# A change to a kernel

A Trainium2 kernel in raw Bass for eight cores. Each change is traced through the code before it is run; then its result is given, and at the end why.

## The inputs

From the reference program:

~~~python
D_MODEL = 2048
BATCH = 16
SEQ = 2048
DEPTH = 1
DEC_BATCH = 8
DEC_SEQ = 16
PAST_LEN = 1024
CHUNK = 64
Q_BLOCK = 128
H_A = 8
DH_A = 64
DK_A = 2 * DH_A
DV_A = 128
H_B = 8
DH_B = 128
N_PREV_CHUNKS = 8
BAND_PAST = N_PREV_CHUNKS * CHUNK
BAND_LEN = BAND_PAST + CHUNK
MAX_REL = 128
H_C = 4
DH_C = 256
N_MEM = 256
N_BRANCH = 3
W_A = H_A * DV_A
W_B = H_B * DH_B
W_C = H_C * DH_C
D_FF = ((8 * D_MODEL + 3 * 256 - 1) // (3 * 256)) * 256
IN_SIZES = [H_A * DK_A, H_A * DK_A, W_A, W_B, W_B, W_B, W_C, N_BRANCH * D_MODEL]
N_IN = sum(IN_SIZES)
SPLIT_IDX = [int(i) for i in np.cumsum(IN_SIZES)[:-1]]
EPS = 1e-6
NEG_INF = -1e30
kernel_name = "gated_hybrid_streaming_encoder_step"
def setup_inputs(seed: int = 0) -> dict:
    key = jax.random.key(seed)
    ks = iter(jax.random.split(key, 48))
    nrm = lambda shape, scale: scale * jax.random.normal(next(ks), shape, jnp.float32)
    gain = lambda n: 1.0 + nrm((DEPTH, n), 0.05)
    lb = min(BAND_PAST, PAST_LEN)
    return {
        "x_prompt": nrm((BATCH, SEQ, D_MODEL), 1.0),
        "x_sample": nrm((DEC_BATCH, DEC_SEQ, D_MODEL), 1.0),
        "cache_a_k": nrm((DEPTH, DEC_BATCH, PAST_LEN, H_A, DK_A), 1.0),
        "cache_a_v": nrm((DEPTH, DEC_BATCH, PAST_LEN, H_A, DV_A), 1.0),
        "cache_b_k": nrm((DEPTH, DEC_BATCH, lb, H_B, DH_B), 1.0),
        "cache_b_v": nrm((DEPTH, DEC_BATCH, lb, H_B, DH_B), 1.0),
        "cache_mem_k": nrm((DEPTH, DEC_BATCH, N_MEM, H_C, DH_C), 1.0),
        "cache_mem_v": nrm((DEPTH, DEC_BATCH, N_MEM, H_C, DH_C), 1.0),
        "mem_prompt": nrm((BATCH, N_MEM, D_MODEL), 1.0),
        "norm_mix_pre": gain(D_MODEL),
        "norm_mix_post": gain(D_MODEL),
        "norm_mem": gain(D_MODEL),
        "w_in": nrm((DEPTH, D_MODEL, N_IN), D_MODEL ** -0.5),
        "b_gate": nrm((DEPTH, N_BRANCH * D_MODEL), 0.1),
        "lambda_q1": nrm((DEPTH, DH_A), 0.1),
        "lambda_k1": nrm((DEPTH, DH_A), 0.1),
        "lambda_q2": nrm((DEPTH, DH_A), 0.1),
        "lambda_k2": nrm((DEPTH, DH_A), 0.1),
        "subln_a": gain(DV_A),
        "rel_bias_b": nrm((DEPTH, H_B, 2 * MAX_REL + 1), 0.1),
        "w_mem_kv": nrm((DEPTH, D_MODEL, 2 * W_C), D_MODEL ** -0.5),
        "w_br_a": nrm((DEPTH, W_A, D_MODEL), W_A ** -0.5),
        "w_br_b": nrm((DEPTH, W_B, D_MODEL), W_B ** -0.5),
        "w_br_c": nrm((DEPTH, W_C, D_MODEL), W_C ** -0.5),
        "w_out": nrm((DEPTH, D_MODEL, D_MODEL), D_MODEL ** -0.5),
        "norm_ffn_pre": gain(D_MODEL),
        "norm_ffn_post": gain(D_MODEL),
        "w_ffn_in": nrm((DEPTH, D_MODEL, 2 * D_FF), D_MODEL ** -0.5),
        "w_ffn_out": nrm((DEPTH, D_FF, D_MODEL), D_FF ** -0.5),
    }
~~~

## The kernel

This version passes the check below. Parts that the changes do not touch are left out, as marked.

~~~python
import math
import contextlib
import numpy as np
import concourse.bass as bass
import concourse.mybir as mybir
import concourse.bacc as bacc
from concourse.bass_utils import run_bass_kernel_spmd
F32 = mybir.dt.float32
BF16 = mybir.dt.bfloat16
AF = mybir.ActivationFunctionType
ALU = mybir.AluOpType
AXX = mybir.AxisListType.X
NCORES = 8
D = 2048
SEQ = 2048
T = 512
PAST = 1024
NS = 16
# ... lines 19 to 26 left out
class U(dict):
# ... lines 28 to 33 left out
    def up(self, by=1):
        self.n += by
        return (self.h, self.n)
# ... lines 37 to 43 left out
        self.free = free
        self.full = None
def host_consts():
# ... lines 47 to 60 left out
    return dict(c_TA=TA, c_TB=TB, c_ident=ident, c_J=J)
def build():
# ... lines 63 to 69 left out
    xp = din("xp", [2, SEQ, D])
    xs = din("xs", [NS, D])
# ... lines 72 to 77 left out
    memp = din("memp", [2, 256, D])
    w_in = din("w_in", [D, 13312])
    w_mem = din("w_mem", [D, D])
    w_br = [din("w_br%d" % i, [1024, D]) for i in range(3)]
    w_out = din("w_out", [D, D])
    w_fi = din("w_fi", [D, 2 * DFF])
    w_fo = din("w_fo", [DFF, D])
# ... lines 85 to 87 left out
    g_mpost = din("g_mpost", [1, D])
    g_fpost = din("g_fpost", [1, D])
# ... lines 90 to 97 left out
    yp = dout("yp", [2, SEQ, D])
    ys = dout("ys", [NS, D])
# ... lines 100 to 121 left out
    x1s = dint("x1s", [8, 5, 128, D], F32)
# ... lines 123 to 129 left out
    st = contextlib.ExitStack()
    with st:
        ps = st.enter_context(nc.psum_tensor("ps", [128, 8, 512], F32))
        cols = st.enter_context(nc.sbuf_tensor("cols", [128, 288], F32))
        ARENA = 211456
        arena = st.enter_context(nc.sbuf_tensor("arena", [128, ARENA // 2], BF16))
# ... lines 136 to 142 left out
            def get(self, n, dt):
                nb = (n * (4 if dt == F32 else 2) + 63) // 64 * 64
                a = self.off
                self.off += nb
                assert self.off <= self.end, "overflow %d > %d" % (self.off, self.end)
                return V(a, n, dt)
# ... lines 149 to 162 left out
        SP_ = [c1.get(SEQ, F32) for _ in range(2)]
        aT = [c1.get(2048, BF16) for _ in range(2)]
        osb = [c1.get(512, BF16) for _ in range(2)]
# ... lines 166 to 168 left out
        yt = [c1b.get(D, F32) for _ in range(5)]
        gbc = c1b.get(D, F32)
# ... lines 171 to 181 left out
        xt = [c3.get(D, F32) for _ in range(2)]
        xnb = c3.get(D, BF16)
        pad_ = c3.get(22 * NT - 10240, BF16)
        c3a = Carver(R3, c3.off)
        P = [c3a.get(2048, BF16) for _ in range(3)]
        TA = c3a.get(SEQ + 128, F32)
        osf = c3a.get(512, F32)
# ... lines 189 to 194 left out
        mTs.append(V(R3 + 16384 + 32 * NT, 16 * NT, BF16).rearrange("p (c t) -> p c t", t=NT))
# ... lines 196 to 198 left out
        xnb2 = V(256, D, BF16)
# ... lines 200 to 209 left out
        C_JS, C_QS = 160, 196
        def col(c, n=1, rows=128):
            return cols[0:rows, c:c + n]
# ... lines 213 to 218 left out
        def sem(name):
            return Count(st.enter_context(nc.semaphore(name)))
# ... lines 221 to 244 left out
        p_done = sem("p_done")
# ... lines 246 to 274 left out
        G = dict(banks=list(range(8)), later=[], ep=[], jobctr=0, now=0.0, hold=set(), busy=set(), pace=[], pace_at=0.0, pace_us=20.0)
# ... lines 276 to 278 left out
        def put(kind, **kw):
            u = U(k=kind, **kw)
            plan.append(u)
            return u
        def evs(*e):
            return [x for x in e if x is not None]
# ... lines 285 to 290 left out
        def grp():
# ... lines 292 to 297 left out
            return Grp(v, 1, evs(bank_free[v]))
        def grp2():
# ... lines 300 to 307 left out
            return Grp(v, 2, evs(bank_free[v], bank_free[v + 1]))
        def fixed(bank, span):
            return Grp(bank, span, evs(*[bank_free[bank + i] for i in range(span)]))
# ... lines 311 to 319 left out
        def later(us, fn):
            G["later"].append((G["now"] + us, fn))
# ... lines 322 to 367 left out
        def ffn_keys():
            o = []
            for half in range(2):
                for pr in range(11):
                    o += [("WFI", 0, half * 11 + pr), ("WFI", 1, half * 11 + pr)]
                for nb in range(8):
                    o += [("WFO", half * 2, nb), ("WFO", half * 2 + 1, nb)]
# ... lines 375 to 383 left out
        W = dict(order=weight_order(), free=[0, 1, 2, 3], next=0, slot={}, cur=0, cast=set(), ring=[],
                 rel=[None] * 4, sto=[None] * 4)
        def pool_turn(done):
            W["ring"].append(done)
            return W["ring"][-4] if len(W["ring"]) > 3 else None
        def wpump():
            while W["free"] and W["next"] < len(W["order"]):
# ... lines 391 to 399 left out
                free = evs(W["rel"][i], W["sto"][i])
# ... lines 401 to 420 left out
        def wrel(h):
            W["rel"][h[0]] = mm_done.now()
            W["free"].append(h[0])
# ... lines 424 to 430 left out
        X = dict(xb=None, xn=xnb)
        def norm_tile(src, rows, ready, dsts, gcol0, xi=None, dfree=()):
# ... lines 433 to 442 left out
            for half in range(2):
                g = grp()
                put("norm_tp", half=half, rows=rows, g=g, xn=v.xn, src=xn)
                close(g)
                e = emptied(g)
                put("norm_out", half=half, rows=rows, g=g, dst=dsts[half], gcol=gcol0 + half * 8, dfree=list(dfree))
# ... lines 449 to 451 left out
        def half_dsts(dst, col0, rows):
            return [dst[:, half * 8:half * 8 + 8, col0:col0 + rows] for half in range(2)]
        def norm_seq(items, gcol0, dfree=()):
            xis = []
            def load(i):
                src, rows, dst, col0 = items[i]
                xi = rr("x", 2)
                ev = x_loaded[xi].up(16)
                xis.append((xi, ev))
                put("xload", dst=xt[xi][0:rows, :], src=src, xi=xi, free=slot_free.get(("x", xi), []), made=[])
            load(0)
            yield
            for i, (src, rows, dst, col0) in enumerate(items):
                if i + 1 < len(items):
                    load(i + 1)
# ... lines 467 to 469 left out
        def block_norm(b):
# ... lines 471 to 473 left out
            if b == SB:
                items.append((xs, NS, slot, T))
            yield from norm_seq(items, C_GPRE, evs(stored.get(("hT", b - 1))) if s else [])
# ... lines 477 to 484 left out
        def nat(src, tt0, rows, w, wev, dst, g, sready, nk=16, k0=0, ncol=256, first=True, last=True):
            for a in range(0, nk, 8):
                n = min(8, nk - a)
                u = put("mm_nat", src=src, t0=tt0, rows=rows, w=w, dst=dst, k0=k0, a=a, n=n, nk=nk, ncol=ncol,
                    start=first and a == 0, stop=last and a + n == nk,
                    free=g.free if first and a == 0 else [], wev=wev if a == 0 else None,
                    sready=sready[k0 + a:k0 + a + n] if len(sready) > 1 else (sready if a == 0 else []))
                if last and a + n == nk and G.get("closes") is g:
# ... lines 493 to 495 left out
        def tform(w, c, nk, src, sk0, sample, sready, ncolw=256):
# ... lines 497 to 504 left out
        def k_transpose(si, sg, cast, npos, stores, rows=128, dropping="sg"):
            g = grp()
            nt = npos // rows
            put("k_tp", src=sg, g=g, nt=nt, rows=rows, cast=cast)
# ... lines 509 to 531 left out
        def fstore(fi, o, f, made, cast):
            def st_():
                ev = f_stored[fi].up(16)
                put("f_store", dst=o, src=f, fi=fi, made=made)
                drop("sf", fi, evs(ev, cast))
# ... lines 537 to 543 left out
        def kv_nat(kind, h0, b, w):
# ... lines 545 to 547 left out
            si, sfree = lease("sg", 4)
            sg = stgb[si].rearrange("p (h t d) -> p h t d", h=2, d=128)
            made = None
            for tq in range(2):
# ... lines 552 to 557 left out
                if f32out:
                    fi, ff = lease("sf", 3)
                    f = stgf[fi]
                    e, made = kv_out(g, ps[:, g.bank, :], f, ff, (dsts, f.rearrange("p (t h d) -> p t h d", t=2, d=128)),
                                     sfree)
# ... lines 563 to 567 left out
                else:
                    put("copy_out", g=g, src=ps[:, g.bank, :].rearrange("p (t h d) -> p t h d", t=2, d=128), dst=dsts,
                        free=sfree, scale=None)
# ... lines 571 to 583 left out
        def kv_sample(kind, h0, w):
            src = hTr[SB % 4]
            si, sfree = lease("sg", 4)
# ... lines 587 to 592 left out
            e, made = kv_out(g, ps[0:NS, g.bank, 0:256], f[0:NS, 0:256], ff,
                             (sg[0:NS, :, 0, :], f[0:NS, 0:256].rearrange("p (h d) -> p h d", d=128)), sfree)
# ... lines 595 to 608 left out
        def kT_direct(h0, b, w):
# ... lines 610 to 612 left out
            for c in range(2):
                g, o = yield from tform(w, c, 16, hTr[b % 4], 0, False, [hready[b]])
                put("copy_out", g=g, src=o, dst=kt3[:, c, :], free=free, scale=None)
                made = emptied(g)
            later(2, lambda: kt_store(ki, kt3, made, k_dests("B", s, h0, j * T, 512, j)))
        def q_proj(t, b, w):
# ... lines 619 to 621 left out
            for c in range(2):
                g, o = yield from tform(w, c, 16, hTr[b % 4], 0, sample, [hready[b]])
                qi, free = lease("qs", 3)
                qs = qst[qi]
                put("copy_out", g=g, src=o, dst=fit(qs, sample), free=free,
                    scale=(0.125, None, None, 128.0 ** -0.5, None, None, 1.0 / 16.0)[t // 4])
                made = emptied(g)
                def st_(c=c, qs=qs, qi=qi, made=made):
                    jobs = [(s, pos, 0, T, j)]
                    if sample:
                        jobs.append((2, PAST, T, NS, 2))
                    for (s_, p_, a, n, j_) in jobs:
                        if t < 4:
                            h = t * 2 + c
                            parts = [(qTA[s_, h, :, p_:p_ + n], qs[:, a:a + n])]
                            key = ("qA", s_, h, j_)
                        elif t < 16:
                            h = (t - 12) * 2 + c
                            parts = [(qTB[s_, h, :, p_:p_ + n], qs[:, a:a + n])]
                            key = ("qB", s_, h, j_)
                        else:
                            parts = [(qTC[s_, t - 24, :, c, p_:p_ + n], qs[:, a:a + n])]
# ... lines 644 to 648 left out
                    drop("qs", qi, [ev])
# ... lines 650 to 676 left out
        def memproj():
            for nb in range(8):
# ... lines 679 to 681 left out
                si, sfree = lease("sg", 4)
                sgf = stgb[si]
                sg = sgf.rearrange("p (s m d) -> p s m d", s=2, d=256)
                for s in range(2):
# ... lines 686 to 692 left out
                    e, made = kv_out(g, ps[:, g.bank, :], f, ff, (sg[:, s], f.rearrange("p (m d) -> p m d", d=256)), sfree)
# ... lines 694 to 707 left out
        def mem_transpose(si, sg, cast, ss, hc, dropping="sg"):
# ... lines 709 to 758 left out
                            src=src[r0:r0 + 512, (h0 + hh) * 128:(h0 + hh + 1) * 128].rearrange("(t p) d -> p t d", p=128),
                            si=si, free=free, turn=turn)
                    yield
                    yield
                    k_transpose(si, sg, ev, 512, k_dests(br, 2, h0, j * 512, 512, j), dropping="sc")
                    yield
        JOBS = dict(A=16, B=16, C=8, sA=1, sB=1, sC=1)
        kvfree = [[], []]
# ... lines 767 to 773 stand in the diff
            f, s, h = head
            sl = kvslot[slot]
            ev = None
            if f[-1] == "C":
                n0, n = (0, SEQ) if f == "C" else (PAST, NS)
                parts = [(sl[:, 0:2 * n].rearrange("p (c t) -> p c t", c=2), qTC[s, h, :, :, n0:n0 + n]),
                         (sl[:, 4096:4608], mkT[s, h]), (sl[:, 4608:5120], mvS[s, h])]
                made = st_of(("mk", s, h), ("mv", s, h), *[("qC", s, h, j, c) for j in (range(4) if s < 2 else (2,)) for c in range(2)])
# ... lines 782 to 803 left out
        class Job:
            def __init__(self, head, i, slot):
# ... lines 806 to 811 left out
                qt = 8 if self.sample and self.br != "C" else i
                self.qt = qt
                self.k0 = max(0, qt - 4) if self.br == "B" else 0
                self.nk = 2 if self.br == "C" else qt + 1 - self.k0
                self.n = 256 if self.br == "C" else (self.nk - 1) * 128 + self.rows
                self.krow = [128] * (self.nk - 1) + [self.rows if self.br != "C" else 128]
                self.st = C_JS + A["j"] % 6 * 6
                A["j"] += 1
                self.nq = 1 if self.sample or self.br == "C" else 4
                self.jq = 0 if self.nq == 1 else i % 4
                self.w = dict(A=1.8 + 3.6 * self.n / 1024, B=3.0, C=2.4)[self.br] if not self.sample else 3.0
        def pair():
            v = 2 + A["pair"] % 2 * 2
            A["pair"] += 1
            return Grp(v, 2, evs(bank_free[v], bank_free[v + 1]))
        def score_parts(job):
            br = job.br
            if br == "C":
                def part():
                    g = pair()
                    put("score", job=job, g=g, m=0, a=0, w=256, kv=job.kv)
                    close(g)
                    nt = 1 if job.sample else 2
                    mx = col(job.st, nt, job.rows)
                    src = ps[0:job.rows, g.bank, 0:256 * nt].rearrange("p (t k) -> p t k", k=256)
                    put("rowmax", g=g, src=src, dst=mx)
                    ev = mx_done.up()
                    pi = A["p"] % 2
                    A["p"] += 1
                    job.p = [pi]
                    put("soft", job=job, jobs=[(P[pi][0:job.rows, t * 256:(t + 1) * 256], src[:, t, :], 1.0, col(job.st + t, 1, job.rows),
                                       job.quad["D"] + t) for t in range(nt)], made=ev, free=pfree[pi], sem=bank_empty[g.bank])
                    job.pdone = [emptied(g)]
                return [part]
# ... lines 846 to 848 left out
            for m in range(maps):
                for a in range(0, n, 1024):
                    def part(m=m, a=a):
                        w = min(1024, n - a)
                        g = pair()
                        put("score", job=job, g=g, m=m, a=a, w=w, kv=job.kv)
                        close(g)
                        if a == 0:
                            job.sb = A["r"] % 2
                            A["r"] += 1
                        sb = SP_[job.sb]
# ... lines 860 to 865 left out
                        mx = job.st + 2 * m + a // 1024
                        put("bias", g=g, dst=sb[0:rows, a:a + w], src=ps[0:rows, g.bank:g.bank + 2, :].rearrange("p b t -> p (b t)")[:, 0:w],
                            bias=bias, init=3.0e38 if a == 0 else col(mx - 1, 1, rows), mx=col(mx, 1, rows),
                            loaded=loaded, free=evs(sfree[job.sb]) if a == 0 else [job.mxev])
                        job.mxev = emptied(g)
                        if br == "A":
                            A["ta"] = [job.mxev]
                        else:
                            A["tb"] = [job.mxev]
                        if a + w == n:
                            if m == 0:
                                pi = A["p"] % 2
                                A["p"] += 1
                                job.p, job.pdone = [pi], []
# ... lines 880 to 891 stand in the diff
            put("combine", job=job, p1=P[job.p[0]][0:job.rows, 0:job.n], p2=P[2][0:job.rows, 0:job.n],
                d1=col(job.quad["D"] + job.jq, 1, job.rows), d2=col(job.st + 4, 1, job.rows), c=col(job.st + 5, 1, job.rows),
                made=job.pdone)
            job.pdone = [comb_done.up()]
            pfree[2] = [job.pdone[0]]
        def transposes(job):
            nt = 2 * (1 if job.sample else 2) if job.br == "C" else job.nk
            chunks = []
            job.at = A["a"] % 2
            A["a"] += 1
            job.atev = []
            for a in range(0, nt, 8):
                def chunk(a=a):
                    m = min(8, nt - a)
                    g = grp()
                    put("p_tp", job=job, src=P[job.p[0]], g=g, a=a, m=m, made=job.pdone)
                    pfree[job.p[0]] = [close(g)]
                    r = job.rows
                    src = psb(g.bank, 1024).rearrange("p (t q) -> p t q", q=128)[:, 0:m, 0:r]
# ... lines 911 to 919 stand in the diff
        def values(job):
            put("pv", job=job, made=job.atev, free=evs(A["o"]) if job.jq == 0 else [])
            ev = mm_done.up()
            atfree[job.at] = ev
            job.quad["full"] = ev
            if job.closes_head:
                kvfree[job.slot] = [ev]
        def quad_fns(job):
            q = job.quad
            rows, br = job.rows, job.br
            nt = job.jq + 1
            width = 128 * nt if br != "C" else 256 * (1 if job.sample else 2)
            D = lambda n: cols[0:rows, q["D"]:q["D"] + n]
            X4 = lambda k, n: cols[0:rows, q["D"] + 4 * k:q["D"] + 4 * k + n]
            nd = nt if br != "C" else (1 if job.sample else 2)
            oi = A["q"] % 2
            A["q"] += 1
            def q1():
                A["o"] = o_read.up()
                put("o_copy", o_read=A["o"], src=ps[0:rows, 7, 0:width], dst=osf[0:rows, 0:width], full=q["full"], free=evs(A["osf"], A.get("ss")),
                    squares=[(osf[0:rows, t * 128:(t + 1) * 128], junk[0:rows, t * 128:(t + 1) * 128], cols[0:rows, q["D"] + 4 + t:q["D"] + 5 + t])
                             for t in range(nt)] if br == "A" else [])
                q["copied"] = A["o"]
                q["ss"] = A["o"]
                if br == "A":
                    q["ss"] = A["ss"] = ss_done.up()
            def qs():
                if br == "A":
                    put("o_sum", D=D(nd), ss=X4(1, nd), t=X4(2, nd), sums=q["ss"])
# ... lines 949 to 951 left out
            def q2():
                ob = osb[oi][0:rows, 0:width]
                wd = width // nd
                put("o_scale", br=br, D=D(nd), r=X4(3, nd), copied=q["copied"], rstd=q.get("rstd"),
                    dst=ob.rearrange("p (t d) -> p t d", d=wd), src=osf[0:rows, 0:width].rearrange("p (t d) -> p t d", d=wd),
                    nd=nd, wd=wd, rows=rows, free=evs(A["osb"][oi]))
                q["osev"] = os_done.up()
                A["osf"] = q["osev"]
            def q3():
                g = grp()
                put("o_tp", src=osb[oi], rows=rows, nb=width // 128, g=g, made=q["osev"], br=br)
                A["osb"][oi] = close(g)
                ti, free = lease("ost", 4)
                if br == "C":
# ... lines 966 to 968 left out
                else:
                    r = rows * nt
# ... lines 971 to 973 left out
                a = T if job.sample else (job.i // 4 * 4 * 128 if br != "C" else job.i * 256) % T
                bb = SB if job.sample else 4 * job.s + (job.i // 4 if br != "C" else job.i // 2)
                ch, nch = dict(A=(job.h, 1), B=(8 + job.h, 1), C=(16 + 2 * job.h, 2))[br]
                o = oTs[bb].rearrange("p (c t) -> p c t", t=NT)[:, ch:ch + nch, a:a + r]
                def st_():
                    ev = ost_stored[ti].up(16)
                    put("o_store", dst=o, src=dst if br == "C" else dst.unsqueeze(1), oi=ti, made=made)
# ... lines 981 to 984 left out
            return [q1, qs, q2, q3]
        def make_jobs(s):
            heads = []
            for h in range(8):
                heads += [("A", s, h), ("B", s, h)]
                if h % 2:
                    heads.append(("C", s, h // 2))
            if s == 0:
                for h in range(8):
                    heads += [("sA", 2, h), ("sB", 2, h)]
                    if h % 2:
                        heads.append(("sC", 2, h // 2))
            jobs = []
            for x, head in enumerate(heads):
                for i in range(JOBS[head[0]]):
                    job = Job(head, i, x % 2)
                    job.hx = x
                    job.opens_head = i == 0
                    job.closes_head = i == JOBS[head[0]] - 1
                    if job.jq == 0:
                        quad = dict(D=C_QS + A.get("quad", 0) % 5 * 16)
                        A["quad"] = A.get("quad", 0) + 1
                    job.quad = quad
                    job.closes_quad = job.nq == 1 or job.jq == 3
                    jobs.append(job)
            return heads, jobs
        def attend(s, dense, total):
            heads, jobs = make_jobs(s)
            per = total / sum(j.w for j in jobs)
            live = [True]
            due = []
# ... lines 1016 to 1018 left out
            def pull(c):
                credit[0] += c
                while live[0] and credit[0] > 0:
                    d = next(dense, None)
                    if d is None:
                        live[0] = False
                        break
                    tick(d)
                    credit[0] -= d
                if not live[0]:
                    tick(c)
                for x in list(due):
                    x[0] -= 1
                    if x[0] <= 0:
                        due.remove(x)
                        x[1]()
            def load(x):
                if x < len(heads):
                    kvs[x] = head_load(heads[x], x % 2)
            def load_bias(x):
                f, s_, h = heads[x]
                if f[-1] == "A":
                    bias[x] = ta_loaded.up(16)
                    put("bias_load", dst=TA, src=c_TA[h], sem=ta_loaded, free=A["ta"], made=[])
                elif f[-1] == "B":
                    bias[x] = tb_loaded.up(16)
                    put("bias_load", dst=TB[:, 384:640], src=tbs[h], sem=tb_loaded, free=A["tb"], made=stored["tb"])
            load(0)
            load(1)
            load_bias(0)
            load_bias(1)
            n = len(jobs)
            def begin(x):
                job = jobs[x]
                if job.opens_head and job.hx > 0:
                    nxt = job.hx + 1
                    if nxt < len(heads):
                        load_bias(nxt)
                parts = score_parts(job)
                def first():
                    job.kv = kvs[job.hx]
# ... lines 1060 to 1102 stand in the diff
        P2 = dict(hT=None, oT=None, mTread=[[], []], m2read=[[], []], m2ev=[None, None], h2free=[], yfree=[[] for _ in range(5)], yready=[[] for _ in range(5)],
                  gbcread=None, sigfree=[[], []], macc=[None, None], uTread=[], uTev=[None] * 22, mTev=[[None] * 16, [None] * 16], hTread=[])
        def load_h(b):
            n = NT if b == SB else T
            v = lambda ap: ap.rearrange("p (c t) -> p c t", t=NT)[:, :, 0:n]
            P2["hT"] = hT_loaded.up(16)
            put("h_load", dst=v(hT_f), src=v(hTs[b]), free=P2["hTread"], made=stored["hT", b])
        def load_o(b):
# ... lines 1111 to 1117 left out
            for i in range(3):
                P2["oT"].append(oT_loaded[i].up(16))
                put("o_load", dst=v(oT_f)[:, i * 8:(i + 1) * 8, 0:n], src=v(oTs[b])[:, i * 8:(i + 1) * 8, 0:n], i=i,
                    free=P2["hTread"], made=[ev for k in keys[i] for ev in stored[k]])
        def merge(b, nps):
# ... lines 1123 to 1125 left out
            for np_ in nps:
                for br in range(3):
                    h1 = wget("WMg", np_, br)
                    h2 = wget("WMb", np_, br)
                    for cc in range(2):
# ... lines 1131 to 1134 left out
                        put("gate", g=g, src=og, dst=sg, bias=col(C_BG + br * 16 + n), free=P2["sigfree"][si])
# ... lines 1136 to 1138 left out
                        u = put("branch", g=g, src=ob, sg=sg, ac=ac, br=br, made=made, prev=P2["macc"][cc],
# ... lines 1140 to 1160 left out
        def outproj(b):
            ms = ORD.index(b) % 2
            mT = mTs[ms]
            for nbp in range(4):
                hs = [wget("WO", 2 * nbp + i) for i in range(2)]
                for tt, rows in tiles(b):
# ... lines 1167 to 1173 left out
                    P2["yready"][tt].append(emptied(g))
# ... lines 1175 to 1188 left out
        def post_norm(b, first):
            gb = gbc_loaded.up(16)
            put("gbc_load", src=(g_mpost if first else g_fpost).partition_broadcast(128), free=evs(P2["gbcread"]))
            tl = tiles(b)
            xis = []
            def load(i):
                tt, rows = tl[i]
                xi = rr("x", 2)
                ev = x_loaded[xi].up(16)
                xis.append((xi, ev))
                put("xload", dst=xt[xi][0:rows, :], src=xrows(b, tt, rows) if first else x1s[b, tt, 0:rows, :], xi=xi,
                    free=slot_free.get(("x", xi), []), made=[] if first else [stored["x1", b, tt]])
            load(0)
            yield
            for i, (tt, rows) in enumerate(tl):
                y = yt[tt][0:rows, :]
                if i + 1 < len(tl):
                    load(i + 1)
# ... lines 1207 to 1217 left out
                def st_(tt=tt, rows=rows, y=y, ev=ev):
# ... lines 1219 to 1221 left out
                    P2["yfree"][tt].append(sv)
# ... lines 1223 to 1231 left out
                P2["yfree"][tt].append(xn_done.now())
# ... lines 1233 to 1244 left out
        def ffn(b):
            sample = b == SB
            m2T = m2Ts[b % 2]
            for half in range(2):
                for pr in range(11):
                    wa = wget("WFI", 0, half * 11 + pr)
                    wb = wget("WFI", 1, half * 11 + pr)
# ... lines 1252 to 1265 left out
                if half == 1:
# ... lines 1267 to 1269 left out
                for nb in range(8):
                    h2 = [wget("WFO", half * 2 + q, nb) for q in range(2)]
                    for tt, rows in tiles(b):
# ... lines 1273 to 1279 left out
                        if half == 0:
# ... lines 1281 to 1323 left out
        def setup2():
# ... lines 1325 to 1342 left out
            for i in range(16):
# ... lines 1344 to 1347 left out
                put("tb", i=i, h=h, d=d, g=g, loaded=hks[i], masks=mk, lam=ll, free=stored.get(("tbw", i - 4)))
                G["hk", i] = close(g)
                e = emptied(g)
                A["tb"] = [e]
# ... lines 1352 to 1354 left out
            stored["tb"] = [stored["tbw", i] for i in range(12, 16)]
# ... lines 1356 to 1368 left out
        def program():
# ... lines 1370 to 1382 left out
            for i in range(2):
                kvfree[i] = [G["memdone"], lam_done.now(), stored["hT", 7], stored["tbw", 15]] + stored["tb"]
            A["ta"] = [mm_done.now()]
# ... lines 1386 to 1396 left out
            done = [mm_done.now(), p_done.now(), os_done.now(), comb_done.now()] + [c_.now() for c_ in ost_stored] + \
                evs(*bank_free)
# ... lines 1399 to 1435 left out
        block = st.enter_context(nc.Block())
        @block.tensor
        def _(e):
            def mm(out, lhsT, rhs, start, stop):
                return e.matmul(out, lhsT, rhs, start=start, stop=stop, skip_group_check=True)
            def score(it):
# ... lines 1442 to 1444 left out
                if job.br == "C":
                    nq = NS if job.sample else SEQ
                    for t in range(1 if job.sample else 2):
                        q0 = job.i * 256 + t * 128
                        for c in range(2):
                            x = mm(ps[0:r, it.g.bank, t * 256:(t + 1) * 256], sl[:, c * nq + q0:c * nq + q0 + r],
# ... lines 1451 to 1459 left out
            def weigh(it):
                job = it.job
                sl = kvslot[job.slot]
                at = aT[job.at]
                r = job.rows
                if job.br == "C":
                    for t in range(1 if job.sample else 2):
                        for mt in range(2):
                            a = (t * 2 + mt) * 128
                            x = mm(ps[0:r, 7, t * 256:(t + 1) * 256], at[:, a:a + r], sl[:, 4608 + mt * 256:4864 + mt * 256],
                                   mt == 0, mt == 1)
                    return x
                for j in range(job.nk):
                    kr = job.krow[j]
                    v0 = 2048 + (job.k0 + j) * 128
                    x = mm(ps[0:r, 7, job.jq * 128:job.jq * 128 + 128], at[0:kr, j * 128:j * 128 + r], sl[0:kr, v0:v0 + 128],
                           j == 0, j == job.nk - 1)
                return x
            for it in plan:
                k = it.k
                if k == "mm_tok":
# ... lines 1481 to 1486 left out
                    for kk in range(it.a, it.a + 4):
                        wk = it.w[:, kk * it.ncolw + it.c * 128:kk * it.ncolw + (it.c + 1) * 128]
                        last = kk == it.nk - 1
                        if it.sample:
                            for h in range(2):
                                x = mm(ps[:, it.bank + h, 0:NH], wk, it.src[:, it.sk0 + kk, h * NH:(h + 1) * NH], kk == 0, last)
                        else:
                            x = mm(ps[:, it.bank, 0:T], wk, it.src[:, it.sk0 + kk, 0:T], kk == 0, last)
                    if last:
# ... lines 1496 to 1516 left out
                elif k == "p_tp":
# ... lines 1518 to 1524 left out
                    for i in range(it.m):
                        kr = 128 if job.br == "C" else job.krow[it.a + i]
# ... lines 1527 to 1529 left out
                elif k == "pv":
# ... lines 1531 to 1535 left out
                elif k == "o_tp":
# ... lines 1537 to 1541 left out
                    for i in range(it.nb):
                        o = i % 2 * 256 + i // 2 * r if it.br == "C" else i * r
                        x = e.transpose(tp[:, o:o + r], it.src[0:r, i * 128:(i + 1) * 128], ident[0:r, 0:r])
                    x.then_inc(mm_done.h, 1)
                elif k == "norm_tp":
# ... lines 1547 to 1549 left out
                    pv = psb(it.g.bank, 1024).rearrange("p (c t) -> p c t", t=128)
                    for i in range(8):
                        c = it.half * 8 + i
                        x = e.transpose(pv[:, i, 0:it.rows], it.src[0:it.rows, c * 128:(c + 1) * 128], ident[0:it.rows, 0:it.rows])
                    x.then_inc(mm_done.h, 1)
                elif k == "k_tp":
# ... lines 1556 to 1558 left out
                    pv = psb(it.g.bank, 1024)
                    for hh in range(2):
                        for tt in range(it.nt):
                            o = hh * 512 + tt * 128
                            x = e.transpose(pv[:, o:o + it.rows], it.src[0:it.rows, hh, tt, :], ident[0:it.rows, 0:it.rows])
                    x.then_inc(mm_done.h, 1)
                elif k == "m_tp":
# ... lines 1566 to 1568 left out
                    pv = psb(it.g.bank, 1024)
                    for i in range(it.n):
                        for c in range(2):
                            for mt in range(2):
                                o = i * 512 + c * 256 + mt * 128
                                x = e.transpose(pv[:, o:o + 128], it.src[:, i, mt, c * 128:(c + 1) * 128], ident)
# ... lines 1575 to 1579 left out
                        mm_done.h, 1)
                elif k == "tb":
                    e.wait_ge(*it.loaded)
                    e.wait_ge(*it.masks)
                    e.wait_ge(*it.lam)
                    for f in it.g.free:
                        e.wait_ge(*f)
                    mm(ps[:, it.g.bank, 0:128], Jf, Hk[it.i % 4], True, True).then_inc(mm_done.h, 1)
# ... lines 1588 to 1593 stand in the diff
                e.activation(out=lc, in_=ss, func=AF.Ln, bias=EPS, scale=1.0 / D).then_inc(act_chain.h, 1)
                e.wait_ge(*own.up())
                return e.activation(out=rc, in_=lc, func=AF.Exp, scale=-0.5)
            for it in plan:
                k = it.k
                if k == "soft":
                    e.wait_ge(*it.made)
                    for f in it.free:
                        e.wait_ge(*f)
                    r = it.job.rows
                    for dst, src, scale, bias, dcol in it.jobs:
                        x = e.activation(out=dst, in_=src, func=AF.Exp, scale=scale, bias=bias, accum_out=cols[0:r, dcol:dcol + 1])
# ... lines 1606 to 1611 stand in the diff
                elif k == "o_copy":
                    e.wait_ge(*it.full)
                    for f in it.free:
                        e.wait_ge(*f)
                    e.activation(out=it.dst, in_=it.src, func=AF.Identity).then_inc(o_read.h, 1)
                    if it.squares:
                        e.wait_ge(*it.o_read)
                        for src, dst, ss in it.squares:
                            x = e.activation(out=dst, in_=src, func=AF.Square, accum_out=ss)
                        x.then_inc(ss_done.h, 1)
                elif k == "norm_rstd":
                    for f in it.ready:
                        e.wait_ge(*f)
                    if it.xb:
                        e.wait_ge(*it.xb)
                    r = it.rows
                    rstd(it.src[0:r, :], it.xn[0:r, :], col(it.c[0], 1, r), col(it.c[1], 1, r), col(it.c[2], 1, r), r).then_inc(
                        rstd_done.h, 1)
                elif k == "copy_out":
# ... lines 1631 to 1636 stand in the diff
                        x = e.activation(out=it.dst, in_=it.src, func=AF.Identity, scale=it.scale)
                    x.then_inc(bank_empty[it.g.bank].h, 1)
                elif k == "kv_f32":
                    e.wait_ge(*it.g.full)
                    for f in it.free:
# ... lines 1642 to 1647 stand in the diff
                    e.activation(out=it.dst, in_=it.src, func=AF.Tanh, bias=it.bias, scale=0.5).then_inc(
                        bank_empty[it.g.bank].h, 1)
                elif k == "silu":
                    e.wait_ge(*it.g.full)
                    for f in it.free:
                        e.wait_ge(*f)
                    e.activation(out=it.dst, in_=it.src, func=AF.Silu).then_inc(bank_empty[it.g.bank].h, 1)
                elif k == "y_set" or (k == "y_out" and not it.dve):
# ... lines 1656 to 1658 left out
                    e.activation(out=it.dst, in_=it.src, func=AF.Identity).then_inc(bank_empty[it.g.bank].h, 1)
                elif k == "lam":
# ... lines 1661 to 1663 left out
                    e.activation(out=col(it.c[0]), in_=col(it.c[0]), func=AF.Exp)
                    e.activation(out=col(it.c[1]), in_=col(it.c[1]), func=AF.Exp).then_inc(lam_exp.h, 1)
        @block.vector
        def _(e):
            own = Count(dve_chain.h)
            for it in plan:
                k = it.k
                if k == "norm_scale":
                    e.wait_ge(*it.rs)
                    e.tensor_scalar(it.dst[0:it.rows, :], it.src[0:it.rows, :], col(it.rc, 1, it.rows), None, ALU.mult).then_inc(
                        xn_done.h, 1)
                elif k == "norm_out":
# ... lines 1676 to 1678 left out
                    pv = psb(it.g.bank, 1024).rearrange("p (c t) -> p c t", t=128)
                    gain = cols[:, it.gcol:it.gcol + 8].unsqueeze(2).to_broadcast([128, 8, it.rows])
                    e.tensor_tensor(it.dst, pv[:, :, 0:it.rows], gain, ALU.mult).then_inc(bank_empty[it.g.bank].h, 1)
                elif k == "kv_cast":
                    e.wait_ge(*it.made)
                    for f in it.free:
                        e.wait_ge(*f)
                    e.tensor_copy(it.dst, it.src).then_inc(sg_cast.h, 1)
                elif k == "k_out":
# ... lines 1688 to 1693 stand in the diff
                    e.wait_ge(*it.loaded)
                    for f in it.free:
                        e.wait_ge(*f)
                    e.tensor_tensor_reduce(out=it.dst, in0=it.src, in1=it.bias, scale=-1.0, scalar=it.init, op0=ALU.add, op1=ALU.min,
                                           accum_out=it.mx).then_inc(bank_empty[it.g.bank].h, 1)
                elif k == "rowmax":
                    e.wait_ge(*it.g.full)
                    e.tensor_reduce(it.dst, it.src, AXX, ALU.max, negate=True).then_inc(mx_done.h, 1)
                elif k == "combine":
# ... lines 1703 to 1706 left out
                    e.scalar_tensor_tensor(it.c, it.c, col(C_NLAM, 1, it.job.rows), it.d1, ALU.mult, ALU.mult).then_inc(dve_chain.h, 1)
# ... lines 1708 to 1711 left out
                elif k == "o_sum":
                    e.wait_ge(*it.sums)
                    e.tensor_tensor(it.t, it.D, it.D, ALU.mult).then_inc(dve_chain.h, 1)
                    e.wait_ge(*own.up())
                    e.scalar_tensor_tensor(it.t, it.t, 128.0 * EPS, it.ss, ALU.mult, ALU.add).then_inc(ov_done.h, 1)
                elif k == "o_scale":
# ... lines 1718 to 1721 left out
                    else:
                        e.wait_ge(*it.copied)
                        e.reciprocal(it.r, it.D).then_inc(dve_chain.h, 1)
                        e.wait_ge(*own.up())
                    r = it.r.unsqueeze(2).to_broadcast([it.rows, it.nd, it.wd])
                    e.scalar_tensor_tensor(it.dst, it.src, 0.5 * (1.0 - LAM_INIT) if it.br == "A" else 0.5, r, ALU.mult,
                                           ALU.mult).then_inc(os_done.h, 1)
                elif k == "o_out":
# ... lines 1730 to 1732 left out
                    if it.gain:
                        e.tensor_scalar(it.dst, it.src, col(C_GSUB), None, ALU.mult).then_inc(bank_empty[it.g.bank].h, 1)
                    else:
                        e.tensor_copy(it.dst, it.src).then_inc(bank_empty[it.g.bank].h, 1)
                elif k == "branch":
                    e.wait_ge(*it.made)
                    e.wait_ge(*it.g.full)
                    if it.prev:
                        e.wait_ge(*it.prev)
# ... lines 1742 to 1758 left out
                elif k == "y_scale":
                    e.wait_ge(*it.rs)
                    e.wait_ge(*it.gbc)
                    e.scalar_tensor_tensor(it.y, it.y, col(it.rc, 1, it.rows), gbc[0:it.rows, :], ALU.mult, ALU.mult).then_inc(
# ... lines 1763 to 1786 left out
                elif k == "lam":
# ... lines 1788 to 1791 left out
                    e.tensor_reduce(col(it.c[0]), lamt[4], AXX, ALU.add).then_inc(dve_chain.h, 1)
# ... lines 1793 to 1795 left out
                    e.tensor_reduce(col(it.c[1]), lamt[4], AXX, ALU.add).then_inc(lam_done.h, 1)
                    e.wait_ge(lam_exp.h, 1)
                    e.tensor_tensor(col(C_LAM), col(it.c[0]), col(it.c[1]), ALU.subtract).then_inc(dve_chain.h, 1)
                    e.wait_ge(*own.up())
                    e.tensor_scalar(col(C_NLAM), col(C_LAM), LAM_INIT, -1.0, ALU.add, ALU.mult).then_inc(lam_done.h, 1)
                    e.wait_ge(lam_done.h, 2)
                elif k == "tb":
# ... lines 1803 to 1807 left out
                    e.scalar_tensor_tensor(TBw[it.i % 4], src, col(C_B0 + it.h), TB[:, m0:m0 + 128], ALU.subtract, ALU.add).then_inc(
# ... lines 1809 to 1834 left out
        def _(e):
            for it in plan:
# ... lines 1837 to 1919 left out
                elif k == "setup2_load":
                    e.dma_start(out=TB, in_=c_TB).then_inc(mask_loaded.h, 16)
                    e.dma_start(out=Jf, in_=c_J).then_inc(lam_loaded.h, 16)
                    e.dma_start(out=col(C_GSUB), in_=bass.AP(tensor=subln.tensor, offset=0, ap=[[1, 128], [1, 1]])).then_inc(
                        lam_loaded.h, 16)
                    for h in range(8):
                        e.dma_start(out=col(C_B0 + h), in_=bass.AP(tensor=rbp, offset=h * 385 + 128, ap=[[0, 128], [1, 1]])
# ... lines 1927 to 1939 left out
def kernel(**inputs):
# ... lines 1941 to 1944 left out
    shared = dict(
# ... lines 1946 to 1949 left out
        g_fpre=f(inputs["norm_ffn_pre"][0]).reshape(16, 128), g_mpost=f(inputs["norm_mix_post"][0]).reshape(1, D),
        g_fpost=f(inputs["norm_ffn_post"][0]).reshape(1, D), b_gate=f(inputs["b_gate"][0]).reshape(48, 128),
# ... lines 1952 to 1958 left out
    for c in range(NCORES):
        m = dict(shared)
# ... lines 1961 to 1969 left out
        in_maps.append(m)
# ... lines 1971 to 1986 left out
~~~

## The check

Each version is built for the chip and then run in the instruction-level simulator with its race detector on. The run must end, and the outputs must be finite and agree with the reference within bounds. A version can fail by a data race, a semaphore race, a deadlock, NaN or inf, wrong values, a read of memory that it has not written, or a refusal by the build. The simulator fills memory that was never written with NaN and refuses most reads of bytes that still belong to an earlier tile.

## Change 1, to the kernel above

~~~diff
--- before.py
+++ after.py
@@ -767,7 +767,7 @@
         sfree = [None, None]
         pfree = [[], [], []]
         atfree = [None, None]
-        A = dict(o=None, osf=None, osb=[None, None], ta=[], tb=[], r=0, p=0, a=0, q=0, j=0, pair=0)
+        A = dict(o=None, osf=None, osb=[None, None], ta=[], tb=[], r=0, p=0, a=0, q=0, j=0, pair=0, soft=[])
         def st_of(*keys):
             return [stored[k] for k in keys]
         def head_load(head, slot):
@@ -880,12 +880,14 @@
                             else:
                                 pi = 2
                                 job.p.append(2)
-                            put("soft", job=job, jobs=[(P[pi][0:rows, 0:n], sb[0:rows, 0:n], -1.0, col(mx, 1, rows),
-                                               job.st + 4 if m == 1 else job.quad["D"] + job.jq)],
-                                made=job.mxev, free=pfree[pi], sem=p_done)
-                            e = p_done.up()
-                            sfree[job.sb] = e
-                            job.pdone.append(e)
+                            def soft(pi=pi, sb=sb, si=job.sb, mx=mx, made=job.mxev):
+                                put("soft", job=job, jobs=[(P[pi][0:rows, 0:n], sb[0:rows, 0:n], -1.0, col(mx, 1, rows),
+                                                   job.st + 4 if m == 1 else job.quad["D"] + job.jq)],
+                                    made=made, free=pfree[pi], sem=p_done)
+                                e = p_done.up()
+                                sfree[si] = e
+                                job.pdone.append(e)
+                            A["soft"].append(soft)
                     parts.append(part)
             return parts
         def combine(job):
@@ -911,9 +913,15 @@
                     dst = aT[job.at][:, a * 128:(a + m) * 128].rearrange("p (t q) -> p t q", q=128)[:, :, 0:r]
                     if r == 128:
                         src, dst = psb(g.bank, 1024)[:, 0:m * 128], aT[job.at][:, a * 128:(a + m) * 128]
+                    part = None
+                    if job.br != "C" and r < 128 and a + m == nt:
+                        part = (dst[0:r, m - 1, :], src[0:r, m - 1, :])
+                        src, dst = src[:, 0:m - 1, :], dst[:, 0:m - 1, :]
+                        if m == 1:
+                            (dst, src), part = part, None
                     A["ev"] = A.get("ev", 0) + 1
                     put("k_out" if job.br == "A" and A["ev"] % 2 else "copy_out", g=g, src=src, dst=dst,
-                        free=evs(atfree[job.at]), scale=None)
+                        free=evs(atfree[job.at]), scale=None, part=part)
                     job.atev.append(emptied(g))
                 chunks.append(chunk)
             return chunks
@@ -1060,43 +1068,44 @@
                     job.bias = bias.get(job.hx)
                     parts[0]()
                 return [first] + parts[1:]
+            def do(act, c):
+                held, A["soft"] = A["soft"], []
+                for f_ in held:
+                    f_()
+                act()
+                pull(c)
+            def pv_act(prev):
+                def pv():
+                    values(prev)
+                    if prev.closes_head:
+                        load(prev.hx + 2)
+                    if prev.closes_quad:
+                        q1, qs, q2, q3 = quad_fns(prev)
+                        q1()
+                        late = 5 if prev.br == "A" and prev.nq == 4 else 0
+                        due.append([1, qs])
+                        due.append([2 + late, q2])
+                        due.append([4 + late, q3])
+                return [pv]
             for p in begin(0):
-                p()
-                pull(3.0)
-            for x in range(n):
-                job = jobs[x]
+                do(p, 3.0)
+            for x in range(n + 1):
                 nxt = begin(x + 1) if x + 1 < n else []
-                acts = []
-                single = x + 1 < n and job.opens_head and jobs[x + 1].opens_head
-                if not single:
-                    acts += nxt[:1]
-                if job.br == "A":
-                    acts.append(lambda: combine(job))
-                if not single:
-                    acts += nxt[1:]
-                if x:
-                    def pv(prev=jobs[x - 1]):
-                        values(prev)
-                        if prev.closes_head:
-                            load(prev.hx + 2)
-                        if prev.closes_quad:
-                            q1, qs, q2, q3 = quad_fns(prev)
-                            q1()
-                            late = 5 if prev.br == "A" and prev.nq == 4 else 0
-                            due.append([1, qs])
-                            due.append([2 + late, q2])
-                            due.append([4 + late, q3])
-                    acts.append(pv)
-                if single:
-                    acts += nxt
-                acts += transposes(job)
+                last = jobs[x - 1] if x else None
+                single = x + 1 < n and x < n and jobs[x].opens_head and jobs[x + 1].opens_head
+                acts = transposes(last) if last else []
+                if last and single:
+                    acts += pv_act(last)
+                half = len(nxt) // 2
+                acts += nxt[:half]
+                if x < n and jobs[x].br == "A":
+                    acts.append(lambda: combine(jobs[x]))
+                acts += nxt[half:]
+                if last and not single:
+                    acts += pv_act(last)
+                w = jobs[min(x, n - 1)].w
                 for act in acts:
-                    act()
-                    pull(per * job.w / len(acts))
-            values(jobs[-1])
-            for q in quad_fns(jobs[-1]):
-                q()
-                pull(3.0)
+                    do(act, per * w / len(acts))
             while due or live[0]:
                 pull(5.0)
             flush()
@@ -1588,6 +1597,7 @@
         @block.scalar
         def _(e):
             own = Count(act_chain.h)
+            lnexp = False
             def rstd(src, junk, ss, lc, rc, rows):
                 e.activation(out=junk, in_=src, func=AF.Square, accum_out=ss).then_inc(act_chain.h, 1)
                 e.wait_ge(*own.up())
@@ -1606,6 +1616,9 @@
                     x.then_inc(it.sem.h, 1)
                 elif k == "o_rstd":
                     e.wait_ge(*it.made)
+                    if not lnexp:
+                        e.preload_act_table_set("natural_log_exp_and_others")
+                        lnexp = True
                     e.activation(out=it.t, in_=it.t, func=AF.Ln, scale=1.0 / 128.0).then_inc(act_chain.h, 1)
                     e.wait_ge(*own.up())
                     e.activation(out=it.r, in_=it.t, func=AF.Exp, scale=-0.5).then_inc(or_done.h, 1)
@@ -1631,6 +1644,8 @@
                     e.wait_ge(*it.g.full)
                     for f in it.free:
                         e.wait_ge(*f)
+                    if it.get("part"):
+                        e.activation(out=it.part[0], in_=it.part[1], func=AF.Identity)
                     if it.scale is None:
                         x = e.activation(out=it.dst, in_=it.src, func=AF.Identity)
                     else:
@@ -1642,6 +1657,7 @@
                         e.wait_ge(*f)
                     e.activation(out=it.dst, in_=it.src, func=AF.Identity).then_inc(bank_empty[it.g.bank].h, 1)
                 elif k == "gate":
+                    lnexp = False
                     e.wait_ge(*it.g.full)
                     for f in it.free:
                         e.wait_ge(*f)
@@ -1688,6 +1704,8 @@
                     e.wait_ge(*it.g.full)
                     for f in it.free:
                         e.wait_ge(*f)
+                    if it.get("part"):
+                        e.tensor_copy(it.part[0], it.part[1])
                     e.tensor_copy(it.dst, it.src).then_inc(bank_empty[it.g.bank].h, 1)
                 elif k == "bias":
                     e.wait_ge(*it.g.full)
~~~

### Trace

1. Hunks in order.
- `A` gains `soft=[]`, a Python list of held closures.
- `score_parts`: for A and B jobs, the `put("soft", ...)`, its `p_done.up()`, `sfree` and `job.pdone.append` move into a closure. Touches `SP_`, `P[0..2]`, and columns at `job.st` and `quad["D"]`.
- `transposes`: the short last key block of a sample job is copied as a separate `part`. Touches a `grp()` bank and `aT`.
- `attend`: adds `do` and `pv_act`; transposes of a job move into the next iteration; the loop runs `n + 1` trips; the tail is removed.
- ScalarE: `lnexp` flag, `preload_act_table_set`, a `part` copy in `copy_out`, and a reset at `gate`.
- VectorE: a `part` copy in `k_out`.

2. Held closures: are any captured values stale at the later call? `pi`, `sb`, `si`, `mx` and `made` are bound as defaults at part time. `m` is the parameter of that part, while `rows` and `n` belong to one call of `score_parts`. `pfree[pi]` is evaluated late, as step 4 examines. `do` empties the list before each act, so a soft trails its part by one act and the dense work pulled between them. The p_done value is taken beside the put, so values follow ScalarE order.

3. `SP_` reuse: a part with `a == 0` waits `evs(sfree[job.sb])`, and `A["r"]` alternates 0, 1. A job's m=0 takes buffer 0 and m=1 buffer 1; the next job's m=0 takes 0 again. By then `do` has issued even the immediately preceding soft, and so the one two uses back. Its p_done value stands in `sfree[0]`. A score row longer than 1024 uses the same buffer for both parts, with its soft registered only at `a + w == n`. This closes.

4. `P` reuse, by hand.
- Before the loop: parts of job 0, P[0].
- Trip 0: parts of job 1 (P[1]), with `combine(0)` between its halves.
- Trip 1: transposes of job 0, parts of job 2 (P[0]), `combine(1)`, pv of job 0.
- Trip x: transposes of x-1, parts of x+1, pv of x-1.

Jobs x-1 and x+1 share an index. The chunks set `pfree[job.p[0]] = [close(g)]` before job x+1's soft is put. For C, the soft is put inside its part, which also follows the transposes. Is the P[2] order right? `half = len(nxt) // 2` splits 2 parts into 1+1 and 4 into 2+2, so `combine(x)` falls before the m=1 parts of x+1. That soft reads `pfree[2]` after `combine` sets `comb_done`. With one part, half is 0 and combine is first. This closes on `pfree[2] = [job.pdone[0]]`.

5. Does `combine(x)` see both events of `job.pdone`? Job x's parts ran in trip x-1; the last held soft is issued by the next `do`, at the latest by the first act of trip x. In trip 0, `do(nxt[0])` issues job 0's m=1 soft before combine. Transposes of x come one trip later and read `job.pdone` when the chunk runs, after it became the comb_done event. For C, `pdone` is set in the part. No gap remains.

6. `aT` and bank 7. Job x-1's buffer was last read by pv of x-3, put in trip x-2, which stored `atfree`. `values(prev)` follows transposes of the same job, so `job.atev` is full. The first pv of a quad waits `A["o"]`, set by q1 inside the pv act that closed the former quad. This closes.

7. KV slots. Heads 0 and 1 are loaded first; `load(prev.hx + 2)` follows the pv that closes a head. With one-job sample heads, trip x has job x in head H, and job x+1 needs H+1, loaded by pv of x-1 in head H-1. `single` is true there, so pv is placed before `nxt`, and `first` reads `kvs[job.hx]` afterward. At a change from 8 C jobs to sA then sB, pv of the last C job falls in a later trip than the load of sA, while sB waits for exactly that pv, and the trip is single. Bias loads occur in `begin(x+1)`, when all of job x's parts have been put, so `A["ta"]` and `A["tb"]` are current.

8. `osf` is one buffer: does q2 of a quad come before q1 of the next? `pull` decrements due entries just after the pv act, so qs runs there and q2 in the following `do`. The shortest trip sequence still has a transposes act between successive pv acts: pv (count 1), transposes (count 2, q2 runs), pv. For A with `late = 5`, q2 needs 7 pulls; the next quad closes four jobs later, each trip having at least 3 acts, hence at least 12. q3 at 9 pulls also precedes the next quad. For one-job quads, `osb[oi]` repeats two quads later; consecutive full trips give at least 6 pulls against q3's 4. On the last trip only transposes and pv remain, but q3 of two quads back already has the pulls it needs. This closes.

9. Columns. `job.st` repeats after six jobs, from 160 to at most 195; `quad["D"]` repeats after five quads, 196 to 275, below 288. Job x+1's soft overwrites the D of job x-4 for one-job quads. The q2 of x-4 was put about three trips earlier on VectorE, ahead of the bias or rowmax that this soft waits on. The Trainium skill states VectorE's queue is strict FIFO. Between A and B jobs, soft reads of `mx` precede reuse through `sfree`.

10. The last trip, x = n: `nxt` is empty, `last = jobs[n-1]`, acts are its transposes and pv; `jobs[x]` is guarded by `x < n`, and `w` uses `min`. `combine(n-1)` ran in trip n-1. No soft can be held after pv; `while due or live[0]` drains q2 and q3. Every wait refers to an earlier put, so no cycle appears.

11. The split copy. For sB, `qt=8`, `k0=4`, `nk=5`: one chunk, m=5. `part` covers rows 0:16 of block 4 and the main copy blocks 0 to 3; the ranges are disjoint. `weigh` reads `at[0:kr, ...]` with kr=16 on the last block, so the dropped rows are unread. Both copies are ScalarE and the second alone increments `bank_empty`; strict FIFO covers the first. For sA, nk=9 gives m=8, then m=1. There `src[:, 0:m - 1, :]` is an empty slice that is never emitted, because `(dst, src), part = part, None` replaces it. Shapes become [16,16]. Whether the slicer accepts 0:0 is in no printed line. Thus `k_out`'s part branch is never taken in practice. Other `copy_out` puts lack the key, and `it.get` returns None, since `U` is a dict.

12. The table preload. The Trainium skill lists `natural_log_exp_and_others` as holding exp and ln, with cheap functions in every set. `silu` does not reset `lnexp`; the skill says the back end puts a load before each activation needing one, so only time is at stake. The method's definition is not printed.

13. Weighing: no race, stale event or deadlock was found. The riskiest new access is the late soft writing P and reading `SP_`; it closes on `do` issuing held closures before the next act and on `sfree[si] = e`. Residual risk is a build refusal of the empty slice or of the preload call. The forecast is a pass.

Verdict before the run: it passes the check (chance of passing: 79 in 100).

### Result

The version passed the check. It also gave the right result on a Trainium2 chip.

## Why change 1 passed

A near version produced NaN or inf:

~~~text
NonfiniteError: ps has 4 nan elements, 0.0390625%
~~~

From that version to this one:

~~~diff
--- before.py
+++ after.py
@@ -914,7 +914,13 @@
                     if r == 128:
                         src, dst = psb(g.bank, 1024)[:, 0:m * 128], aT[job.at][:, a * 128:(a + m) * 128]
+                    part = None
+                    if job.br != "C" and r < 128 and a + m == nt:
+                        part = (dst[0:r, m - 1, :], src[0:r, m - 1, :])
+                        src, dst = src[:, 0:m - 1, :], dst[:, 0:m - 1, :]
+                        if m == 1:
+                            (dst, src), part = part, None
                     A["ev"] = A.get("ev", 0) + 1
                     put("k_out" if job.br == "A" and A["ev"] % 2 else "copy_out", g=g, src=src, dst=dst,
-                        free=evs(atfree[job.at]), scale=None)
+                        free=evs(atfree[job.at]), scale=None, part=part)
                     job.atev.append(emptied(g))
                 chunks.append(chunk)
@@ -1639,4 +1645,6 @@
                     for f in it.free:
                         e.wait_ge(*f)
+                    if it.get("part"):
+                        e.activation(out=it.part[0], in_=it.part[1], func=AF.Identity)
                     if it.scale is None:
                         x = e.activation(out=it.dst, in_=it.src, func=AF.Identity)
@@ -1697,4 +1705,6 @@
                     for f in it.free:
                         e.wait_ge(*f)
+                    if it.get("part"):
+                        e.tensor_copy(it.part[0], it.part[1])
                     e.tensor_copy(it.dst, it.src).then_inc(bank_empty[it.g.bank].h, 1)
                 elif k == "bias":
~~~

The weak place is the copy of a sample job's last, short key block. Its transpose fills only `kr` = 16 partitions (`job.krow`), while the unsplit copy takes `[:, 0:m, 0:r]` over 128. For branch B, `nk` is 5, so one chunk reads 128 × 5 × 16 = 10240 elements, of which 112 × 16 = 1792 were not produced by this chunk's transposes.

The message fits exactly: 4 / 10240 = 0.0390625%. Branch A's chunks would hold 16384 or 2048 elements, so the B copy is pinned by the count. The four NaN are likely fp32 leftovers of the bank read as bf16; the message does not name the earlier writer.

`part = (dst[0:r, m - 1, :], src[0:r, m - 1, :])` limits the last block to written rows, `src[:, 0:m - 1, :]` leaves full blocks, and `if it.get("part"):` emits the extra ScalarE copy. `weigh` reads only `at[0:kr, ...]`, so the dropped rows are not needed.

The kernel before change 1 had the whole-block copy too. Nothing printed guards it; likely its order left finite bits in that bank, and the moved transposes altered this. The deciding rule, that the run stops at a NaN in the bf16 operand of such a copy even in unused rows, comes from the message.

The trace in hindsight. Step 11 met the deciding lines and closed the read side correctly: disjoint ranges, dropped rows unread. It did not see what the split prevents, a source read of rows that the short transpose leaves unwritten. Step 13 says "The riskiest new access is the late soft"; the near run shows the short block's copy was the one that broke.

One further step is false, though harmless: step 10 says "`combine(n-1)` ran in trip n-1", but `make_jobs` ends its list with a C or sC head, so the last job is of branch C, the guard `jobs[x].br == "A"` skips it, and its `pdone` comes from its own part. No other false step was found. The recounts hold: columns 160 to 195 and 196 to 275, `nk` 9 and 5, 7 pulls against 12, and 6 against 4.

Step 3's buffer pattern rests on `maps`, whose line is left out; it fits two-map A jobs, while one-map jobs would alternate. The result settles the doubts on the empty slice in step 11 and the preload call in step 12: both build.

To carry over. When a reorder moves transposes to other moments or PSUM banks, check that each copy out covers only the partitions its transposes wrote, above all for a short last block. Leftover bits in unused rows can be NaN to the checker even if no later instruction reads them.
